# A change to a kernel

A Trainium2 kernel in Tile. Each change is traced through the code before it is run; then its result is given, and at the end why.

## The inputs

From the reference program:

~~~python
D_MODEL = 1024
BATCH = 1
SEQ = 256
DEPTH = 2
CHUNK = 64
D_A = 512
CONV_A_WIDTH = 31
D_B = 512
POOL_WINDOWS = (2, 4, 8, 16)
POOL_GROUPS = len(POOL_WINDOWS)
POOL_GROUP_DIM = D_B // POOL_GROUPS
D_MIX_EVEN = D_A + D_B
IN_EVEN = 2 * D_A + D_B
D_C = 512
CONV_C_WIDTH = 3
D_D = 512
SGU_BLOCK = 128
SGU_HEADS = 4
SGU_HEAD_DIM = D_D // SGU_HEADS
D_MIX_ODD = D_C + D_D
IN_ODD = 3 * D_C + 2 * D_D
D_FF_DENSE = 2816
N_EXPERTS = 8
TOP_K = 2
D_FF_EXPERT = 3584
ALPHA = (2 * DEPTH) ** 0.25
BETA = (8 * DEPTH) ** -0.25
LN_EPS = 1e-5
N_EVEN = (DEPTH + 1) // 2
N_ODD = DEPTH // 2
kernel_name = "hybrid_conv_pool_shortconv_sgu_moe_deepnorm"
~~~

The reference program's inputs, by name, type and shape:

~~~text
x: float32 [1, 256, 1024]
even_w_in: float32 [1, 1024, 1536]
even_conv_a_w: float32 [1, 31, 512]
even_conv_a_b: float32 [1, 512]
even_norm_a_g: float32 [1, 512]
even_norm_a_b: float32 [1, 512]
even_pool_w: float32 [1, 4, 128, 128]
even_pool_scale: float32 [1, 512]
even_w_out: float32 [1, 1024, 1024]
even_ln1_g: float32 [1, 1024]
even_ln1_b: float32 [1, 1024]
even_ffn_w_gate: float32 [1, 1024, 2816]
even_ffn_w_up: float32 [1, 1024, 2816]
even_ffn_w_down: float32 [1, 2816, 1024]
even_ln2_g: float32 [1, 1024]
even_ln2_b: float32 [1, 1024]
odd_w_in: float32 [1, 1024, 2560]
odd_conv_c_w: float32 [1, 3, 512]
odd_sgu_norm_g: float32 [1, 512]
odd_sgu_norm_b: float32 [1, 512]
odd_sgu_w: float32 [1, 4, 128, 128]
odd_sgu_b: float32 [1, 4, 128]
odd_w_out: float32 [1, 1024, 1024]
odd_ln1_g: float32 [1, 1024]
odd_ln1_b: float32 [1, 1024]
odd_router: float32 [1, 1024, 8]
odd_moe_w_gate: float32 [1, 8, 1024, 3584]
odd_moe_w_up: float32 [1, 8, 1024, 3584]
odd_moe_w_down: float32 [1, 8, 3584, 1024]
odd_ln2_g: float32 [1, 1024]
odd_ln2_b: float32 [1, 1024]
~~~

## The kernel

This version passes the check below. Parts that the changes do not touch are left out, as marked.

~~~python
from collections import deque
from contextlib import ExitStack
import concourse.bass as bass
import concourse.tile as tile
from concourse import mybir
from concourse._compat import with_exitstack
F32 = mybir.dt.float32
F32R = mybir.dt.float32r
I32 = mybir.dt.int32
U32 = mybir.dt.uint32
AF = mybir.ActivationFunctionType
OP = mybir.AluOpType
AX = mybir.AxisListType
PSUM = bass.MemoryType.PSUM
P = 128
T = 256
D = 1024
DB = D // P
FF = 2816
FE = 3584
NE = 8
ALPHA = 4.0 ** 0.25
EPS = 1e-5
WIN_TAPS = 31
E_TAPS = 6
LNS = ("even_ln1", "even_ln2", "odd_ln1")
RSQRT_SEED = 0x5F3759DF
HI_BUFS, LO_BUFS = 6, 5
LOOK_HI, LOOK_LO = 4, 3
# ... lines 30 to 36 stand in the diff
AHEAD = {"ft": (0, 50), "fd": (20, 24), "fa": (2, 17), "fc": (3, 48), "fe": (7, 50), "fb": (8, 56), "f0": (9, 16), "f1": (10, 60)}
IN_HI, IN_LO = (15, 16, 17), (18, 19)
TAIL, TAIL_HI, TAIL_LO = 12, 2, 1
RANK_AT = 1
FILL = (5, 2, 5, 4)
PUMPS = (9, 9, 10, 6, 10)
PLAIN_B, PLAIN_Y = 0, 1
HOLD_EARLY, HOLD_FF = 1, 9
CUT_FF, CUT_GATE = 3, 6
FIRST_CUT = 1
WARM = (6, 0, 0)
FAST1, HI1, LO1 = True, 5, 4
ZL = (1, 3)
TURN_AT = (6, 6)
CAPS = (64, 160, 128, 128, 64, 64, 64, 64)
STARTS = ((0, 0), (2, 2), (1, 6), (6, 4), (4, 6), (5, 8), (3, 10), (7, 12))
FBLOCKS = ((0, 1024), (1024, 1024), (2048, 1024), (3072, 512))
class Halves:
    def __init__(self, tiles):
        self.tiles = tiles
    def __getitem__(self, at):
        p, k, f = at
        if isinstance(k, int):
            return self.tiles[k // 4][p, k % 4, f]
        q = k.start // 4
        return self.tiles[q][p, k.start - 4 * q:k.stop - 4 * q, f]
@with_exitstack
def tile_trunk(ctx: ExitStack, tc: tile.TileContext, a: dict, out: bass.AP, caps=CAPS, starts=STARTS,
               stop=None, dump=None):
    nc = tc.nc
    te, ve, se, pe_, sy = nc.tensor, nc.vector, nc.scalar, nc.gpsimd, nc.sync
    ctx.enter_context(tc.manual_schedule())
    consts = ctx.enter_context(tc.tile_pool(name="consts", bufs=1))
    rawp = ctx.enter_context(tc.tile_pool(name="rawp", bufs=RAW_BUFS))
    hip = ctx.enter_context(tc.tile_pool(name="hip", bufs=HI_BUFS))
    lop = ctx.enter_context(tc.tile_pool(name="lop", bufs=LO_BUFS))
    tok = ctx.enter_context(tc.tile_pool(name="tok", bufs=1))
    small = ctx.enter_context(tc.tile_pool(name="small", bufs=4))
    early = ExitStack()
    fx = ctx.enter_context(tc.tile_pool(name="fx", bufs=1, side="right"))
    big = early.enter_context(tc.tile_pool(name="big", bufs=1))
    lnp = early.enter_context(tc.tile_pool(name="lnp", bufs=1))
    psum = ctx.enter_context(tc.tile_pool(name="psum", bufs=4, space=PSUM))
    def bank(tag="mm"):
        return psum.tile([P, 512], F32, name=tag, tag=tag)
    def mm(o, lhsT, rhs, start, stop):
        te.matmul(o, lhsT, rhs, start=start, stop=stop)
    chunks, slot_pools = [], {"ra": rawp}
    raws, his, los, ahead = {}, {}, {}, {}
    state = {"use": 0}
    def cols_chunk(w, c0):
        chunks.append((lambda: w[:, c0:c0 + 256].rearrange("(k p) f -> p k f", p=P), DB, 256))
    def rows_chunk(w, r0):
        chunks.append((lambda: w[r0:r0 + 256, :].rearrange("(k p) f -> p k f", p=P), 2, D))
    def block_chunk(w, r0, c0):
        chunks.append((lambda: w[r0:r0 + 512, c0:c0 + 512].rearrange("(k p) f -> p k f", p=P), 4, 512))
    def raw_half(n):
        c, h = divmod(n, 2)
        src, k, f = chunks[c]
        if c in ahead and ahead[c] in ("whi", "wlo"):
            if c not in raws:
                pool = hip if ahead[c] == "whi" else lop
                raws[c] = [pool.tile([P, k // 2, f], F32, name=ahead[c]) for _ in range(2)]
                for i, r in enumerate(raws[c]):
                    sy.dma_start(r, src()[:, i * k // 2:(i + 1) * k // 2, :])
            return raws[c][h]
        if c not in raws:
            tag = ahead.get(c, "raw")
            raws[c] = slot_pools[tag[:2]].tile([P, k, f], F32, name="raw", tag=tag)
            v = src()
            if c < FIRST_CUT:
                for i in range(2):
                    sy.dma_start(raws[c][:, :, i * P:(i + 1) * P], v[:, :, i * P:(i + 1) * P])
            elif c < len(chunks) - LAST_CUT:
                sy.dma_start(raws[c], v)
            else:
                for i in range(2):
                    sy.dma_start(raws[c][:, i * k // 2:(i + 1) * k // 2, :], v[:, i * k // 2:(i + 1) * k // 2, :])
        return raws[c][:, :, h * P:(h + 1) * P] if k == DB else raws[c][:, h * k // 2:(h + 1) * k // 2, :]
    spare = []
    made = {"hi": 0, "lo": 0}
    plain = set()
    def prep(hi_to, lo_to):
        hi_to, lo_to = (min(v, 2 * len(chunks) - 1) for v in (hi_to, lo_to))
        while made["hi"] <= hi_to:
            n = made["hi"]
            made["hi"] += 1
            r = raw_half(n)
            if n not in his and n not in plain:
                his[n] = hip.tile(list(r.shape), F32R, name="whi")
                se.activation(his[n], r, AF.Copy)
        while made["lo"] <= lo_to:
            n = made["lo"]
            made["lo"] += 1
            if n not in los and n not in plain:
                r = raw_half(n)
                los[n] = lop.tile(list(r.shape), F32R, name="wlo")
                ve.tensor_tensor(los[n], r, his[n].bitcast(F32), op=OP.subtract)
    def spare_half():
        if not spare:
            two = rawp.tile([P, 2, D], F32R, name="held", tag="raw")
            spare.extend((two[:, 0, :], two[:, 1, :]))
        return spare.pop(0)
    def hold(n):
        r = raw_half(n)
        for d in (his, los):
            if n not in d:
                d[n] = spare_half().rearrange("p (k f) -> p k f", k=r.shape[1])
                if d is his:
                    se.activation(his[n], r, AF.Copy)
                else:
                    ve.tensor_tensor(los[n], r, his[n].bitcast(F32), op=OP.subtract)
    def use(count=1):
        n = state["use"]
        state["use"] = n + count
        if count == 1:
            end = n > 2 * len(chunks) - TAIL
            prep(n + (TAIL_HI if end else LOOK_HI), n + (TAIL_LO if end else LOOK_LO))
# ... lines 155 to 157 left out
    def use_plain():
        n = state["use"]
        state["use"] = n + 1
        prep(n + LOOK_HI, n + LOOK_LO)
        return raw_half(n)
# ... lines 163 to 165 left out
    mg, mu, md = a["odd_moe_w_gate"][0], a["odd_moe_w_up"][0], a["odd_moe_w_down"][0]
# ... lines 167 to 194 left out
    for c in range(max(c1 for _, c1 in AHEAD.values())):
        if c in IN_HI + IN_LO:
            continue
        tag = min((v[0], t) for t, v in held_by.items() if t == "raw" or AHEAD[t][0] <= c < AHEAD[t][1])[1]
# ... lines 199 to 203 left out
    for n, g in enumerate(passes):
# ... lines 205 to 221 left out
    def expert(p, w, r0, nr, c0, ncol):
        def src():
            if p and p not in eid_reg:
                eid_reg[p] = sy.value_load(ctli[0:1, p:p + 1], min_val=0, max_val=NE - 1)
            if p == 0:
                v = w[0, r0:r0 + nr, c0:c0 + ncol]
            else:
                v = w[bass.ds(eid_reg[p], 1), r0:r0 + nr, c0:c0 + ncol].rearrange("o r f -> (o r) f")
            return v.rearrange("(k p) f -> p k f", p=P)
        chunks.append((src, nr // P, ncol))
    for what, p, f in plan:
        f0, nf = FBLOCKS[f]
        for h in range(nf // 256):
            if not any(n == P for _, n in _blocks(caps[p])):
                plain.update((2 * len(chunks), 2 * len(chunks) + 1))
            if what == "d":
                expert(p, md, f0 + h * 256, 256, 0, D)
            else:
                rows = D * 256 // nf
                expert(p, mg if what == "g" else mu, h * rows, rows, f0, nf)
# ... lines 242 to 244 left out
    def stay_warm(n, w, m=None):
        m = w[:, 0:512] if m is None else m
        b = bank("acc") if n else None
        for _ in range(n):
            mm(b[:, :m.shape[1]], w[:, 0:P], m, True, True)
    ev = ctx.enter_context(ExitStack())
    evp = ev.enter_context(tc.tile_pool(name="evp", bufs=1))
# ... lines 252 to 259 left out
    X = tok.tile([P, 2, D], F32, name="tok")
    for t in range(2):
        sy.dma_start(X[:, t, :], x_in[t * P:(t + 1) * P, :])
    ones = consts.tile([P, P], F32)
    ve.memset(ones, 1.0)
    ident = consts.tile([P, P], F32)
    ve.memset(ident, 1.0)
    pe_.affine_select(ident, ident, pattern=[[1, P]], compare_op=OP.is_equal, fill=0.0, base=0,
# ... lines 268 to 270 left out
    pe_.affine_select(upper, ones, pattern=[[1, P]], compare_op=OP.is_gt, fill=0.0, base=0,
                      channel_multiplier=-1)
    def bcast(src, n):
        return bass.AP(tensor=src.tensor, offset=src.offset, ap=[[0, P], [1, n]])
    def row_bcast(pool, src, n, name, tag=None):
        t = pool.tile([P, n], F32, name=name, tag=tag or name)
        pe_.dma_start(t, bcast(src, n))
# ... lines 278 to 284 left out
    def load_vecs():
        b = bank()
        te.transpose(b[:, 0:28], vrow, ident[:28, :28])
        te.transpose(b[:, 128:252], crow, ident[:124, :124])
        se.activation(vecs, b[:, 0:28], AF.Copy)
        se.activation(convw, b[:, 128:252], AF.Copy)
    def load_gains():
        b = bank("acc")
        te.transpose(b[:, 0:48], lrow, ident[:48, :48])
        se.activation(lnv, b[:, 0:48], AF.Copy)
    def split_T(src, dst, t):
        for q in range(2):
            b = bank()
            for k in range(4):
                te.transpose(b[:, k * P:(k + 1) * P], src[:, (4 * q + k) * P:(4 * q + k + 1) * P], ident)
# ... lines 300 to 302 left out
    def gained_T(dst, t, q, ln):
        bs = [bank("acc" if t else "mm") for _ in range(2)]
        for k in range(4):
            c = 4 * q + k
            o = bs[k // 2][:, k % 2 * P:(k % 2 + 1) * P]
            if t in quick:
                mm(o, X[:, t, c * P:(c + 1) * P], quick[t][0], True, True)
            else:
                te.transpose(o, X[:, t, c * P:(c + 1) * P], ident)
        for k in range(4):
            c = 4 * q + k
            o = bs[k // 2][:, k % 2 * P:(k % 2 + 1) * P]
            g, b = (lnv[:, 16 * LNS.index(ln) + i + c:][:, :1] for i in (0, 8))
            if k < 2:
                se.activation(dst[:, k, :], o, AF.Identity, scale=g, bias=b)
            else:
                ve.tensor_scalar(dst[:, k, :], o, g, b, op0=OP.mult, op1=OP.add)
    def turn_split(dst, ln):
        cs = {}
        def turn(t, q, part):
            h = dst[:, 4 * q:4 * q + 4, t * P:(t + 1) * P]
            if part == 0:
                cs[t, q] = evac[0][:, 512 * q:512 * (q + 1)].rearrange("p (k f) -> p k f", k=4)
                gained_T(cs[t, q], t, q, ln)
                se.activation(h, cs[t, q], AF.Copy)
# ... lines 328 to 331 left out
    def ws_tile(w, xT, b=None, t=None):
        wh, wl = w
        if b is None:
            b = bank()
# ... lines 336 to 338 left out
        for k in range(DB):
# ... lines 340 to 342 left out
            if k < DB - 1:
                mm(o, wh[:, k, :], x_, k == 0, False)
                mm(ol, wl[:, k, :], xl, False, False)
            else:
                mm(ol, wl[:, k, :], xl, False, False)
                mm(o, wh[:, k, :], x_, False, True)
        return b
    evac = []
    def combine(b, o=None):
        c = evac[0][:, 1024 + T * (evac[1] % 2):][:, 0:T]
        se.activation(c, b[:, T:], AF.Copy)
# ... lines 354 to 356 left out
        ve.tensor_tensor(o, b[:, :T], c, op=OP.add)
        return o
    def wm(o, lh, ll, wh, wl, start, stop):
        mm(o, lh, wh, start, False)
        mm(o, ll, wh, False, False)
        mm(o, lh, wl, False, stop)
    def split(dst_hi, dst_lo, y, scale=None):
        if scale is None:
            se.activation(dst_hi, y, AF.Copy)
            ve.tensor_tensor(dst_lo, y, dst_hi.bitcast(F32), op=OP.subtract)
        else:
            se.activation(dst_hi, y, AF.Copy, scale=scale)
            ve.scalar_tensor_tensor(dst_lo, y, scale, dst_hi.bitcast(F32), op0=OP.mult, op1=OP.subtract)
    def rstd_of(v):
        n = v.shape[1]
        def new(name):
            return small.tile([P, n], F32, name=f"{name}{n}", bufs=4 if n == 1 else 2)
        def times(y, h):
            u = new("ln_u")
            if n == 1:
                ve.tensor_scalar(u, y, y, h, op0=OP.mult, op1=OP.mult)
            else:
                ve.tensor_tensor(u, y, y, op=OP.mult)
                ve.tensor_tensor(u, u, h, op=OP.mult)
            return u
        e, y = new("ln_v"), new("ln_y")
        ve.tensor_scalar(e, v, EPS, None, op0=OP.add)
        ve.tensor_scalar(y.bitcast(I32), e.bitcast(I32), -0.5, float(RSQRT_SEED), op0=OP.mult, op1=OP.add)
        h = [new("ln_h") for _ in range(2)]
        for a_, f in zip(h, (-0.5, -1.6875)):
            ve.tensor_scalar(a_, e, f, None, op0=OP.mult)
        u, t, z, r = times(y, h[0]), new("ln_t"), new("ln_z"), new("ln_y")
        ve.scalar_tensor_tensor(t, u, 5.0 / 3.0, u, op0=OP.add, op1=OP.mult)
        ve.scalar_tensor_tensor(z, t, 1.25, y, op0=OP.add, op1=OP.mult)
        ve.scalar_tensor_tensor(r, times(z, h[1]), 2.25, z, op0=OP.add, op1=OP.mult)
        return r
    def aggregate(st):
        mv = small.tile([P, 2], F32, name="ln_mv", bufs=2)
        ve.bn_aggr(mv, st)
        return mv
    def half(h):
        return slice(h * 512, (h + 1) * 512)
    def stats(parts):
        st = small.tile([P, len(parts), 6], F32, name="ln_st")
        for i, s in enumerate(parts):
            ve.bn_stats(st[:, i, :], s)
        return aggregate(st)
    def residual(xres, acc, t, h, st):
        s = slice(h * 512, (h + 1) * 512)
        ve.scalar_tensor_tensor(xres[:, t, s], xres[:, t, s], ALPHA, acc, op0=OP.mult, op1=OP.add)
        ve.bn_stats(st[:, h, :], xres[:, t, s])
    quick = {}
    def unit(t, st, fast):
        r = X[:, t, :]
        quick.pop(t, None)
        mv = aggregate(st)
        off = small.tile([P, 1], F32, name="ln_off", bufs=2)
        if fast:
            ve.tensor_scalar(off, mv[:, 0:1], -1.0, None, op0=OP.mult)
            for h in range(2):
                s = slice(h * 512, (h + 1) * 512)
                se.activation(r[:, s], r[:, s], AF.Identity, bias=off)
            rs = rstd_of(mv[:, 1:2])
            diag = lnp.tile([P, P], F32, name="rstds", bufs=2)
            ve.tensor_scalar(diag, ident, rs, None, op0=OP.mult)
            quick[t] = diag, rs
            return
        rs = rstd_of(mv[:, 1:2])
        ve.tensor_scalar(off, mv[:, 0:1], rs, -1.0, op0=OP.mult, op1=OP.mult)
        for h in range(2):
            s = slice(h * 512, (h + 1) * 512)
            se.activation(r[:, s], r[:, s], AF.Identity, scale=rs, bias=off)
    def level(t):
        if t in quick:
            for h in range(2):
                r = X[:, t, half(h)]
                se.activation(r, r, AF.Copy, scale=quick[t][1])
    def affine(gb, t, h):
        r = X[:, t, half(h)]
        ve.tensor_tensor(r, r, gb[0][:, half(h)], op=OP.mult)
        ve.tensor_tensor(r, r, gb[1][:, half(h)], op=OP.add)
    def gains(which, rows):
        for i, w in enumerate(("_g", "_b")):
            pe_.dma_start(rows[:, i, :], bcast(a[which + w][0], D))
        return rows[:, 0, :], rows[:, 1, :]
    def residual_ln(acc, lhs, ws, which, turn, nxt, more, last=False):
        sts = [small.tile([P, 2, 6], F32, name="ln_st") for _ in range(2)]
# ... lines 444 to 446 left out
        def rows(t, upto):
            while left[t] and len(left[t]) > 2 * len(ws) - upto:
                h, i = left[t].pop(0)
                s = half(h)
                lh, ll = lhs(i, t)
                wm(acc[t][h], lh, ll, ws[i][0][:, 0, s], ws[i][1][:, 0, s], False, i == len(ws) - 1)
        rows(0, 8)
        rows(1, 8 if last else TURN_AT[0])
        for h in range(2):
            residual(X, acc[0][h], 0, h, sts[0])
        unit(0, sts[0], not last)
        residual(X, acc[1][0], 1, 0, sts[1])
        if last:
            residual(X, acc[1][1], 1, 1, sts[1])
# ... lines 461 to 465 left out
        if not last:
            residual(X, acc[1][1], 1, 1, sts[1])
        turn(0, 1, 1)
        at = state["use"]
        prep(state["use"] + (more if last or not FAST1 else HI1), made["lo"] - 1)
        unit(1, sts[1], FAST1 and not last)
        prep(state["use"] + more, state["use"] + (0 if last else more - 1 if not FAST1 else LO1))
# ... lines 473 to 489 left out
    def out_proj(yT, hook=None, plain_y=None):
        acc = [[bank("acc") for _ in range(2)] for _ in range(2)]
# ... lines 492 to 494 left out
        for i in range(4):
            w = use() if plain_y is None else use_plain()
            for t in range(2):
                if plain_y is None:
                    lh, ll = lhs(i, t)
                for h in range(2):
                    s = slice(h * 512, (h + 1) * 512)
                    if plain_y is not None:
                        mm(acc[t][h], plain_y[:, i, t * P:(t + 1) * P], w[:, 0, s], i == 0, False)
                        continue
                    wm(acc[t][h], lh, ll, w[0][:, 0, s], w[1][:, 0, s], i == 0, False)
            if hook is not None:
                hook(i)
        return acc, lambda i, t: lhs(4 + i, t), use(4)
    raw_half(0)
    raw_half(2)
    sy.dma_start(crow, a["even_conv_a_w"][0].rearrange("k (j p) -> (k j) p", p=P))
    for i, n in enumerate(names):
        sy.dma_start(vrow[4 * i:4 * i + 4, :], a[n][0].rearrange("(j p) -> j p", p=P))
    sy.dma_start(vrow[16:28, :], a["odd_conv_c_w"][0].rearrange("k (j p) -> (k j) p", p=P))
    m0 = evp.tile([P, 4, T], F32, name="m0")
    m1 = evp.tile([P, 4, P], F32, name="m1")
    ramp = evp.tile([P, 4, 16], F32, name="ramp", tag="prod", bufs=3)
# ... lines 518 to 524 left out
    xT = big.tile([P, DB, 2 * T], F32R, name="big")
    for t in range(2):
        split_T(X[:, t, :], xT, t)
# ... lines 528 to 530 left out
    sy.dma_start(gw, a["even_pool_w"][0].rearrange("g c d -> c g d"))
    for i, n in enumerate(n + w for n in LNS for w in ("_g", "_b")):
        sy.dma_start(lrow[8 * i:8 * i + 8, :], a[n][0].rearrange("(j p) -> j p", p=P))
# ... lines 534 to 563 left out
    held = [fx.tile([P, n, P], F32, name="diag", tag=tag) for n, tag in ((16, "ft"), (4 * E_TAPS - 16, "fd"))]
# ... lines 565 to 603 left out
    bs = [bank("acc") for _ in range(2)]
# ... lines 605 to 622 left out
    bs = [bank("acc") for _ in range(2)]
# ... lines 624 to 630 left out
    bs = [bank("acc") for _ in range(2)]
# ... lines 632 to 643 left out
    def conv_norm(i):
# ... lines 645 to 648 left out
        bs = []
# ... lines 650 to 653 left out
        mv = small.tile([P, 2, 2], F32, name="ln_mv2", bufs=1)
        for t, b in enumerate(bs):
            st = small.tile([P, 1, 6], F32, name="ln_st1", bufs=2)
            ve.bn_stats(st[:, 0, :], b)
            ve.bn_aggr(mv[:, t, :], st)
        rs = rstd_of(mv[:, :, 1])
# ... lines 660 to 664 left out
    def conv_out(q):
# ... lines 666 to 670 left out
        for jj in range(2):
            j = 2 * q + jj
            s = evp.tile([P, T], F32, name="prod", bufs=3)
            se.activation(s, b[:, jj * T:(jj + 1) * T], AF.Silu, scale=vec("even_norm_a_g", j),
                          bias=vec("even_norm_a_b", j))
# ... lines 676 to 712 left out
        ve.tensor_tensor(s, s, sg, op=OP.mult)
# ... lines 714 to 723 left out
    acc, lhs, ws = out_proj(yT, hook, yb if PLAIN_Y else None)
    ev.close()
    fe = ctx.enter_context(tc.tile_pool(name="fe", bufs=1, side="right"))
    evac.append(fe.tile([P, 2048], F32, name="evac", tag="fe"))
# ... lines 728 to 736 left out
    acc = [[bank("acc") for _ in range(2)] for _ in range(2)]
# ... lines 738 to 755 left out
    fy = ctx.enter_context(tc.tile_pool(name="fy", bufs=1, side="right"))
# ... lines 757 to 759 left out
    fc = fy.tile([P, 4, 512], F32, name="fc")
# ... lines 761 to 783 left out
    def gate_norm(t):
        mv = stats([vd[:, t, :]])
        rs = rstd_of(mv[:, 1:2])
# ... lines 787 to 789 left out
    residual_ln(acc, ff_lhs, ws, "even_ln2", turn_split(x2T, "even_ln2"), gate_rows, 4 + 3)
    evac[0] = fx.tile([P, 2048], F32, name="evac2", tag="fd")
    gb = gains("even_ln2", fe.tile([P, 2, D], F32, name="rows2", tag="fe"))
    if dumped("x2", early):
        return
    b = bank()
    for h in range(4):
        te.transpose(b[:, h * P:(h + 1) * P], sw[:, h, :], ident)
    se.activation(fb[:, 1024:1536], b, AF.Copy)
    yT = big.tile([P, DB, 2 * T], F32R, name="big")
    uT = fa[:, 1, :].rearrange("p (j t) -> p j t", j=4)
    for pair in range(2):
        for h in range(2):
            w = use()
# ... lines 804 to 808 left out
    for pair in range(2):
        for h in range(2):
            w = use()
            combine(ws_tile(w, x2T), vT[:, 2 * pair + h, :])
    for n in range(2):
        b = bank()
        for h in range(4):
            mm(b[:, h * P:(h + 1) * P], vd[:, n, h * P:(h + 1) * P], swT[:, h, :], True, True)
        s = fc[:, 3, :]
        ve.tensor_tensor(s, b, sbs, op=OP.add)
# ... lines 819 to 824 left out
    for pair in range(2):
        for h in range(2):
            w = use()
# ... lines 828 to 832 left out
            for k in (1, 2):
                ve.scalar_tensor_tensor(vT[:, j, :], gc[:, k:k + T], vecs[:, 16 + 4 * k + j:17 + 4 * k + j],
                                        vT[:, j, :], op0=OP.mult, op1=OP.add)
            affine(gb, pair, h)
    for pair in range(2):
        for h in range(2):
            w = use()
# ... lines 840 to 843 left out
    rt = lnp.tile([P, DB, NE], F32, name="rt")
    pe_.dma_start(rt, a["odd_router"][0].rearrange("(k p) e -> p k e", p=P))
    tri = [[0, 2], [1, NE]]
    iota_e2 = consts.tile([P, 2, NE], F32)
    pe_.iota(iota_e2, pattern=tri, base=0, channel_multiplier=0, allow_small_or_imprecise_dtypes=True)
    vals = consts.tile([P, 6, NE], F32)
    pe_.iota(vals[:, 4, :], pattern=[[1, NE]], base=0, channel_multiplier=0, allow_small_or_imprecise_dtypes=True)
    iota_p = consts.tile([P, NE, NE], F32)
    pe_.iota(iota_p, pattern=[[1, NE], [0, NE]], base=0, channel_multiplier=0,
             allow_small_or_imprecise_dtypes=True)
    keyofs = consts.tile([P, NE], F32)
    pe_.iota(keyofs, pattern=[[-1, NE]], base=NE - 1, channel_multiplier=0,
             allow_small_or_imprecise_dtypes=True)
    ve.memset(keyofs[:, 0:1], 65536.0)
    capt = consts.tile([P, NE], F32)
    for p in range(NE):
        ve.memset(capt[:, p:p + 1], float(caps[p]))
    slots = {}
# ... lines 862 to 865 left out
        slots[base, n] = t_
    def cst(shape, name, dt=F32):
        return consts.tile(shape, dt, name=name)
    m8, idx, idf = cst([P, 2, NE], "m8"), cst([P, 2, NE], "idx", U32), cst([P, 2, NE], "idf")
    xrT = []
    def logits_T(t, q, part):
        if part == 0:
            if not xrT:
                two = big.tile([P, 2, DB, P], F32, name="xrt", tag="big")
                xrT.extend(two[:, i] for i in range(2))
            gained_T(xrT[t][:, 4 * q:4 * q + 4, :], t, q, "odd_ln1")
    def logits(t, part):
        if part:
            return
        b = bank()
        for k in range(DB):
            mm(b[:, :NE], xrT[t][:, k, :], rt[:, k, :], k == 0, k == DB - 1)
        ve.max(m8[:, t, :], b[:, :NE])
        ve.max_index(idx[:, t, :], m8[:, t, :], b[:, :NE])
    se.activation(warm, warm, AF.Exp)
    acc, lhs, ws = out_proj(yT)
    gb = gains("odd_ln1", fx.tile([P, 2, D], F32, name="rows", tag="fd"))
    residual_ln(acc, lhs, ws, "odd_ln1", logits_T, logits, 4, True)
# ... lines 889 to 892 left out
    e1, e2, sel = cst([P, 2, NE], "e1"), cst([P, 2, NE], "e2"), cst([P, 2, NE], "sel")
    ve.tensor_tensor(e1, iota_e2, idf[:, :, 0:1].to_broadcast([P, 2, NE]), op=OP.is_equal)
    ve.tensor_tensor(e2, iota_e2, idf[:, :, 1:2].to_broadcast([P, 2, NE]), op=OP.is_equal)
    ve.tensor_tensor(sel, e1, e2, op=OP.add)
    sm = cst([P, 4, 2], "sm")
    ve.tensor_tensor(sm[:, 0, :], m8[:, :, 1], m8[:, :, 0], op=OP.subtract)
    se.activation(sm[:, 1, :], sm[:, 0, :], AF.Exp)
    se.activation(warm, sm[:, 1, 0:1], AF.Silu)
    b = bank()
    mm(b[:, 0:8], upper, sel[:, 0, :], True, True)
    mm(b[:, 8:16], upper, sel[:, 1, :], True, False)
    mm(b[:, 8:16], ones, sel[:, 0, :], False, True)
    bc = bank()
    mm(bc[:, 0:8], ones, sel[:, 0, :], True, False)
    mm(bc[:, 0:8], ones, sel[:, 1, :], False, True)
    stay_warm(WAIT[3], ws[-1][0][:, 0, :])
    s1, cnt = vals[:, 0:2, :], vals[:, 5, :]
    ve.scalar_tensor_tensor(s1, b[:, 0:16].rearrange("p (t e) -> p t e", t=2), 1.0, sel, op0=OP.add,
                            op1=OP.mult)
    gates = vals[:, 2:4, :]
    def gating():
        ve.tensor_scalar(sm[:, 2, :], sm[:, 1, :], 1.0, None, op0=OP.add)
        ve.reciprocal(sm[:, 2, :], sm[:, 2, :])
        ve.tensor_tensor(sm[:, 3, :], sm[:, 1, :], sm[:, 2, :], op=OP.mult)
        ve.tensor_tensor(e1, e1, sm[:, 2, :, None].to_broadcast([P, 2, NE]), op=OP.mult)
        ve.tensor_tensor(e2, e2, sm[:, 3, :, None].to_broadcast([P, 2, NE]), op=OP.mult)
        ve.tensor_tensor(gates, e1, e2, op=OP.add)
        ve.tensor_copy(cnt, bc[:, 0:8])
    mop = ctx.enter_context(tc.tile_pool(name="mop", bufs=2, reuse_waits="tile"))
# ... lines 922 to 944 left out
    def drain():
        while events or due:
            tick()
    def step(kept=0):
        tick(kept)
        n = state["use"]
        return use(), raw_half(n)
    valsP = cst([P, 6, NE], "valsP")
    s1P, gateP = valsP[:, 0:2, :], valsP[:, 2:4, :]
    oh = cst([P, NE, NE], "oh")
    sq = [P, NE, NE]
    ctli = cst([P, NE + 1], "ctli", I32)
    def ranking():
        key, rank = cst([P, NE], "key"), cst([P, NE], "rank")
        ve.scalar_tensor_tensor(key, cnt, 8.0, keyofs, op0=OP.mult, op1=OP.add)
        c = mop.tile([P, 6, NE, NE], F32, name="bypos", tag="mh", bufs=2)
        ve.tensor_tensor(c[:, 0], key[:, None, :].to_broadcast(sq), key[:, :, None].to_broadcast(sq), op=OP.is_gt)
        ve.tensor_reduce(rank, c[:, 0], axis=AX.X, op=OP.add)
        ve.tensor_tensor(oh, iota_p, rank[:, None, :].to_broadcast(sq), op=OP.is_equal)
        ve.tensor_tensor(c, oh[:, None, :, :].to_broadcast([P, 6, NE, NE]),
                         vals[:, :, None, :].to_broadcast([P, 6, NE, NE]), op=OP.mult)
        ve.tensor_reduce(valsP, c, axis=AX.X, op=OP.add)
        ve.tensor_tensor(key, valsP[:, 5, :], capt, op=OP.is_gt)
        ve.tensor_copy(ctli[:, 0:NE], valsP[:, 4, :])
        ve.tensor_reduce(ctli[:, NE:NE + 1], key, axis=AX.X, op=OP.max)
    blocks = [_blocks(c) for c in caps]
    Xg, Sg = {}, {}
    many = {}
    def nth(what):
        many[what] = many.get(what, -1) + 1
# ... lines 975 to 984 left out
    def slot64(i):
        if i % 4 == 0:
            return own()[:, 0:512].rearrange("p (k s) -> p k s", s=64)
        if "f1" not in many:
            many["f1"] = fx.tile([P, 3, DB, 64], F32, name="f1k", tag="f1")
        return many["f1"][:, i % 4 - 1]
    def own():
        if "fe" not in many:
            many["fe"] = fe.tile([P, 2048], F32, name="fek", tag="fe")
        return many["fe"]
    def picked(wide):
        i = nth(wide)
        if not wide:
            return slot64(i - 1) if i else mop.tile([P, DB, 64], F32, name="xg0", tag="xgw", bufs=1)
        return mop.tile([P, DB, 2 * P], F32R, name="xgw", bufs=1) if i % 2 else \
            fx.tile([P, DB, 2 * P], F32R, name="xgw2", tag="f0")
    def taker(p, wide):
        i = nth(("sgT", wide))
        if p in (0, last):
            return mop.tile([P, T], F32R if wide else F32, name="sgT", bufs=1)
        if not wide:
            return own()[:, 512 + T * (i % 6):][:, 0:T]
        return keep(fy, "fa")[:, 2:4, :].rearrange("p a (k s) -> p (a k) s", s=T)[:, i % 4, :]
    def plain_picked(xg, q, b):
        se.activation(xg[:, 4 * q:4 * q + 4, 0:b.shape[2]], b, AF.Copy)
    def first_picked(xg, q, b):
        for k in range(4):
            c = 4 * q + k
            g_, b_ = (lnv[:, 16 * LNS.index("odd_ln1") + i + c:][:, :1] for i in (0, 8))
            if k < 2:
                se.activation(xg[:, c, :], b[:, k, :], AF.Identity, scale=g_, bias=b_)
            else:
                ve.tensor_scalar(xg[:, c, :], b[:, k, :], g_, b_, op0=OP.mult, op1=OP.add)
    def gather(p, bi):
        base, n = blocks[p][bi]
        it, wide = slots[base, n], n == P
        S = mop.tile([P, 2, P], F32, name="S", bufs=2)
        sv = s1P if p else s1
# ... lines 1023 to 1025 left out
        if p == last:
            G = mop.tile([P, 2, P], F32, name="S", bufs=2)
# ... lines 1028 to 1031 left out
        def pick(q):
            b = bank()
            take()
            for k in range(4):
                for t in range(2):
                    mm(b[:, k * n:(k + 1) * n], X[:, t, (4 * q + k) * P:(4 * q + k + 1) * P], S[:, t, 0:n],
                       t == 0, t == 1)
            ks = slice(4 * q, 4 * q + 4)
# ... lines 1040 to 1044 left out
        def flip():
            b = bank()
            take()
            for t in range(2):
                te.transpose(b[:, t * P:(t + 1) * P], G[:, t, :], ident)
            o = Sg[p, bi] = taker(p, wide)
            frees(se.activation, o.bitcast(F32) if p == last else o, b[:, :T], AF.Copy)
# ... lines 1052 to 1056 left out
    sgate, mh = {}, {}
    def late():
        if "fd" not in many:
            many["fd"] = fx.tile([P, 2048], F32, name="fdk", tag="fd")
# ... lines 1061 to 1075 left out
    def project(what, p, f):
# ... lines 1077 to 1079 left out
        bs = []
        def sums(bi):
            if not bs:
                bs.extend([bank() for _ in range(nf // 512 if n == P else 1)] for _, n in blocks[p])
                take(n_banks)
            return bs[bi]
        def wide_mm(h, bi, w, raw):
            for j in range(kb):
                k = kb * h + j
                l = Xg[p, bi][:, k, :]
                for c, b in enumerate(sums(bi)):
                    s = slice(512 * c, 512 * c + 512)
                    wm(b, l[:, 0:P], l[:, P:2 * P], w[0][:, j, s], w[1][:, j, s], k == 0, k == DB - 1)
        def narrow_mm(h, bi, w, raw):
            for j in range(kb):
                k = kb * h + j
                for c in range(2):
                    mm(sums(bi)[0][64 * c:64 * c + 64, 0:half_f], Xg[p, bi][:, k, :],
                       raw[:, j, half_f * c:half_f * (c + 1)], k == 0, k == DB - 1)
        def slim_mm(h, bi, w, raw):
            for j in range(kb):
                k = kb * h + j
                for c in range(2):
                    at = 64 * (k % 2) + 32 * c
                    mm(sums(bi)[0][at:at + 32, 0:half_f], Xg[p, bi][:, k, 0:32],
                       raw[:, j, half_f * c:half_f * (c + 1)], k < 2, k >= DB - 2)
        over_halves(p, f, {P: wide_mm, 64: narrow_mm, 32: slim_mm}, n_banks)
        for bi, (base, n) in enumerate(blocks[p]):
            frees(shaped, p, f, what, bi, bs[bi] if n == P else [bs[bi][0][:, 0:half_f]], n=len(bs[bi]))
    def shaped(p, f, what, bi, vs):
        nf = FBLOCKS[f][1]
        wide, slim = blocks[p][bi][1] == P, blocks[p][bi][1] == 32
        if what == "g":
            if wide:
                s = row0(0, 2)[:, 0:nf]
            elif p == 0 or len(blocks[p]) > 1:
                s = mop.tile([P, 512], F32, name="sgate", bufs=1)
            else:
                s = row0(2 + nth("sgate") % 2)
            if not wide:
                s = s[0:64 if slim else P, 0:nf // 2]
            sgate[p, f, bi] = s
            if slim:
                v = vs[0]
                se.activation(s, v[64:P], AF.Copy)
                ve.tensor_tensor(s, v[0:64], s, op=OP.add)
                vs = [s]
            for i, v in enumerate(vs):
                n = v.shape[1]
                se.activation(s[:, n * i:n * (i + 1)], v, AF.Silu)
            return
        s = sgate.pop((p, f, bi))
        if slim:
            v = vs[0]
            for i in range(nf // 2 // T):
                t, c = own()[0:64, 512 + 5 * T * i:][:, 0:T], slice(T * i, T * (i + 1))
                se.activation(t, v[64:P, c], AF.Copy)
                ve.tensor_tensor(t, v[0:64, c], t, op=OP.add)
                ve.tensor_tensor(s[:, c], t, s[:, c], op=OP.mult)
        else:
            for i, v in enumerate(vs):
                c = slice(v.shape[1] * i, v.shape[1] * (i + 1))
                ve.tensor_tensor(s[:, c], v, s[:, c], op=OP.mult)
        mh.setdefault((p, f), {})[bi] = []
        for i in range(len(vs)):
            c = slice(vs[i].shape[1] * i, vs[i].shape[1] * (i + 1))
            later(TURNED_AT + i, turned, p, f, bi, s[:, c], banks=1)
    def turned(p, f, bi, s):
        b = bank()
        take()
        m, n = s.shape
        for k in range(n // P):
            te.transpose(b[:, k * m:(k + 1) * m], s[:, k * P:(k + 1) * P], ident[:m, :m])
        frees(parted if blocks[p][bi][1] == P else copied, p, f, bi, b[:, 0:n // P * m])
    def parted(p, f, bi, v):
        y = mop.tile([P, 4, 2 * P], F32R, name="mh", bufs=2)
        split(y[:, :, 0:P], y[:, :, P:2 * P], v.rearrange("p (k s) -> p k s", k=4))
        mh[p, f][bi].append(y)
    def copied(p, f, bi, v):
        if p:
            y = part_of(fy, "fb", 4, [512], F32)
        else:
            y = mop.tile([P, 512], F32, name="mh0", tag="mh", bufs=2) if f < starts[1][1] else row0(2 + f % 2)
# ... lines 1163 to 1166 left out
    def down(p, f):
        nf = FBLOCKS[f][1]
        for bi, (_, n) in enumerate(blocks[p]):
# ... lines 1170 to 1173 left out
        n_banks = sum((2 if n == P else 1) * spill[bi] for bi, (_, n) in enumerate(blocks[p]))
        new = [bi for bi in range(len(spill)) if f == 0 or spill[bi]]
        def sums(bi):
            if new:
                for i in new:
                    n = blocks[p][i][1]
                    macc[p, i] = [bank("mm" if spill[i] else "acc")[:, 0:256 if n == 32 else 512]
# ... lines 1181 to 1186 left out
        def wide_mm(j, bi, w, raw):
            l = rows[bi][j // 4][:, j % 4, :]
            for h in range(2):
                s = slice(h * 512, (h + 1) * 512)
                wm(sums(bi)[h], l[:, 0:P], l[:, P:2 * P], w[0][:, 0, s], w[1][:, 0, s], *ends_of(bi, j))
        def narrow_mm(j, bi, w, raw):
# ... lines 1193 to 1195 left out
            for c in range(P // n):
                mm(sums(bi)[0][n * c:n * c + n, :], rows[bi][0][:, at:at + n], raw[:, 0, 8 * n * c:8 * n * (c + 1)],
# ... lines 1198 to 1204 left out
        if f == NFB - 1:
# ... lines 1206 to 1210 left out
            if p == max((n0, i, q) for i, (q, n0) in enumerate(starts) if n0 == dict(starts)[p])[2]:
# ... lines 1212 to 1215 left out
        at = max(clock["n"] + 2, clock["free"])
# ... lines 1217 to 1228 left out
    def spilled(p, f, bi, banks):
        if f == 0:
            ysum[p, bi] = [part_of(fy, "fc", 4, [512], F32)[:, 0:b.shape[1]] for b in banks]
        for y, b in zip(ysum[p, bi], banks):
            if f == 0:
                ve.tensor_copy(y, b)
            else:
                ve.tensor_tensor(y, y, b, op=OP.add)
    parts = {}
    def settle(p, bi, h):
        y = (ysum if spills[p][bi] else macc)[p, bi][h]
        hi, lo = (keep(fy, "fa")[:, i, :] for i in range(2))
        split(hi, lo, y)
        parts[p, bi, h] = hi, lo
    def settled(p, bi):
# ... lines 1244 to 1246 left out
        b = macc[p, bi][0]
        y = parts[p, bi] = part_of(fy, "fc", 4, [512], F32)[:, 0:b.shape[1]]
        se.activation(y, b, AF.Copy)
    def gate(p, t):
        return gates[:, t, 0:1] if p == 0 else gateP[:, t, p:p + 1]
    def scatter(p, bi, t, h):
        b = bank()
        take()
        for i, y in enumerate(parts[p, bi, h]):
            mm(b, Sg[p, bi][:, t * P:(t + 1) * P], y, i == 0, i == 1)
        frees(taken, p, t, half(h), b)
    def scatter_few(p, bi, t, i):
        n = blocks[p][bi][1]
        for h in range(2):
            b, c = bank(), 64 // n * h + i
            take()
            r, b = slice(n * c, n * c + n), b[:, 0:8 * n]
            mm(b, Sg[p, bi][r, t * P:(t + 1) * P], parts[p, bi][r, :], True, True)
            frees(taken, p, t, slice(8 * n * c, 8 * n * c + 8 * n), b)
    def taken(p, t, s, b):
        r = total[0][:, t, s]
        ve.scalar_tensor_tensor(r, b, gate(p, t), r, op0=OP.mult, op1=OP.add)
    gathers = {}
    at = len(plan)
    for n, p in sorted([(plan.index(("g", p, 0)), p) for p, n0 in starts if n0], reverse=True):
        at = min(at, n - 1)
        for bi in reversed(range(len(blocks[p]))):
            at -= 1
            gathers[plan[at]] = (p, bi)
    total_at = plan.index(("d", starts[0][0], NFB - 1)) - 3
    flip = gather(0, 0)
    gating()
    prep(state["use"] + FILL[0], state["use"] + FILL[1])
    drain()
    for t in range(2):
        for h in range(2):
            affine(gb, t, h)
    later(4, flip)
    prep(state["use"] + FILL[2], state["use"] + FILL[3])
    total = []
    def start_total():
        total.append(fx.tile([P, 2, D], F32, name="total", tag="ft"))
# ... lines 1289 to 1334 stand in the diff
        take(0 if t else 1)
        mm(F[t, h], ident, total[0][:, t, half(h)], True, False)
    end = len(plan) - len(passes[-1])
    for n, item in enumerate(plan):
        if n == RANK_AT:
            later(4, ranking)
        if n == total_at:
# ... lines 1342 to 1352 stand in the diff
                    later(d, carry, t, h, banks=0 if t else 1)
        if n >= end:
            drain()
        if n == len(plan) - 1:
            for (t, h), d in CARRY.items():
                if d >= 4:
                    later(d - 3, carry, t, h, banks=0 if t else 1)
        if item[0] == "d":
            down(*item[1:])
        else:
            project(*item)
    drain()
    lnf = mop.tile([P, 2, D], F32, name="lnf", tag="xgw", bufs=1)
    for i, n in enumerate(("odd_ln2_g", "odd_ln2_b")):
        pe_.dma_start(lnf[:, i, :], bcast(a[n][0], D))
    for bi in range(len(blocks[last])):
        if spills[last][bi]:
            spilled(last, NFB - 1, bi, macc[last, bi])
        else:
            n = len(macc[last, bi])
            ysum[last, bi] = [row0(i) for i in range(n)]
            if n == 1:
                y, b = ysum[last, bi][0], macc[last, bi][0]
                se.activation(y[0:64], b[0:64], AF.Copy)
                ve.tensor_copy(y[64:P], b[64:P])
            else:
                se.activation(ysum[last, bi][0], macc[last, bi][0], AF.Copy)
                ve.tensor_copy(ysum[last, bi][1], macc[last, bi][1])
    for t in range(2):
        for h in range(2):
            nb = len(blocks[last])
            for bi in range(nb):
                if (t, h) not in F:
                    F[t, h] = bank()
                y, r = (ysum[last, bi][h], slice(0, P)) if blocks[last][bi][1] == P else \
# ... lines 1388 to 1414 stand in the diff
        "even_pool_scale", "even_w_out", "even_ln1_g", "even_ln1_b", "even_ffn_w_gate", "even_ffn_w_up",
        "even_ffn_w_down", "even_ln2_g", "even_ln2_b", "odd_w_in", "odd_conv_c_w", "odd_sgu_norm_g",
        "odd_sgu_norm_b", "odd_sgu_w", "odd_sgu_b", "odd_w_out", "odd_ln1_g", "odd_ln1_b", "odd_router",
        "odd_moe_w_gate", "odd_moe_w_up", "odd_moe_w_down", "odd_ln2_g", "odd_ln2_b"]
def kernel(**inputs):
    import numpy as _np
    import concourse.bacc as _bacc
    from concourse.bass_utils import run_bass_kernel_spmd as _run
    nc = _bacc.Bacc("TRN2", target_bir_lowering=False, num_devices=1)
    arrays, args = {}, {}
    for name in _INS:
        v = _np.ascontiguousarray(inputs[name])
        arrays[f"in_{name}"] = v
        args[name] = nc.dram_tensor(f"in_{name}", v.shape, mybir.dt.from_np(v.dtype), kind="ExternalInput").ap()
    o = nc.dram_tensor("out_0", (1, T, D), F32, kind="ExternalOutput").ap()
    with tile.TileContext(nc) as tc:
        tile_trunk(tc, args, o)
    r = _run(nc, [arrays], core_ids=[0])
    return r.results[0]["out_0"]
~~~

## The check

Each version is built for the chip and then run in the instruction-level simulator with its race detector on. The run must end, and the outputs must be finite and agree with the reference within bounds. A version can fail by a data race, a semaphore race, a deadlock, NaN or inf, wrong values, a read of memory that it has not written, or a refusal by the build. The simulator fills memory that was never written with NaN and refuses most reads of bytes that still belong to an earlier tile. Tile gives a tile its slot at its first write; tiles of one tag take their slots in the order in which the code first writes them, while other ready work may be reordered; a deadlock over slots is found when the kernel is built.

## Change 1, to the kernel above

~~~diff
--- before.py
+++ after.py
@@ -30,7 +30,6 @@
 RAW_BUFS = 8
 WAIT = (6, 12, 6, 2)
 CARRY = {(1, 0): 1, (1, 1): 2, (0, 0): 3, (0, 1): 3}
-IF_AT = 7
 CARRY_AT = 1
 TURNED_AT = 3
 LAST_CUT = 2
@@ -1289,46 +1288,6 @@
         for i in range(4):
             t, s = i // 2, slice(i % 2 * 512, (i % 2 + 1) * 512)
             later(1 + 3 * i, pe_.tensor_scalar, total[0][:, t, s], X[:, t, s], ALPHA, None, OP.mult)
-    def over_capacity():
-        R = total[0]
-        flag = nc.values_load(ctli[0:1, NE:NE + 1], min_val=0, max_val=1)
-        with tc.If(flag > 0):
-            capE, over = cst([P, NE], "capE"), cst([P, 2, NE], "over")
-            c = small.tile([P, NE, NE], F32, name="bypos", bufs=1)
-            ve.tensor_tensor(c, oh, capt[:, :, None].to_broadcast(sq), op=OP.mult)
-            ve.tensor_reduce(capE, c.rearrange("p a e -> p e a"), axis=AX.X, op=OP.add)
-            for t in range(2):
-                ve.tensor_tensor(over[:, t, :], s1[:, t, :], capE, op=OP.is_gt)
-            ve.tensor_tensor(over, over, gates, op=OP.mult)
-            xf = fx.tile([P, DB, T], F32, name="xf", tag="f0")
-            for t in range(2):
-                for q in range(2):
-                    b = bank()
-                    for k in range(4):
-                        te.transpose(b[:, k * P:(k + 1) * P], X[:, t, (4 * q + k) * P:(4 * q + k + 1) * P], ident)
-                    se.activation(xf[:, 4 * q:4 * q + 4, t * P:(t + 1) * P], b.rearrange("p (k f) -> p k f", k=4),
-                                  AF.Copy)
-            for e in range(NE):
-                with tc.For_i(0, FE, P) as f0:
-                    wgu = fy.tile([P, 2, DB, P], F32, name="fbgu", tag="fc")
-                    for i, w in enumerate((mg, mu)):
-                        sy.dma_start(wgu[:, i], w[e][:, bass.ds(f0, P)].rearrange("(k p) f -> p k f", p=P))
-                    wdt = fx.tile([P, D], F32, name="fbd", tag="f1")
-                    sy.dma_start(wdt, md[e][bass.ds(f0, P), :])
-                    bs = [bank(), bank()]
-                    for i in range(2):
-                        for k in range(DB):
-                            mm(bs[i][:, :T], wgu[:, i, k, :], xf[:, k, :], k == 0, k == DB - 1)
-                    s = mop.tile([P, 512], F32, name="fbh", tag="sgate", bufs=1)[:, 0:T]
-                    se.activation(s, bs[0][:, :T], AF.Silu)
-                    ve.tensor_tensor(s, s, bs[1][:, :T], op=OP.mult)
-                    for t in range(2):
-                        for h in range(2):
-                            sl = slice(h * 512, (h + 1) * 512)
-                            b = bank()
-                            mm(b, s[:, t * P:(t + 1) * P], wdt[:, sl], True, True)
-                            ve.scalar_tensor_tensor(R[:, t, sl], b, over[:, t, e:e + 1], R[:, t, sl], op0=OP.mult,
-                                                    op1=OP.add)
     F = {}
     def carry(t, h):
         F[t, h] = bank("acc" if t else "mm")
@@ -1342,11 +1301,6 @@
             start_total()
         if item in gathers:
             later(1, gather, *gathers[item])
-        if n == end - IF_AT:
-            drain()
-            for c in range(made["hi"] // 2, state["use"] // 2 + RAW_BUFS):
-                raw_half(2 * c)
-            over_capacity()
         if n == end - CARRY_AT:
             for (t, h), d in CARRY.items():
                 if d < 4:
@@ -1388,27 +1342,70 @@
                     (ysum[last, bi][0], slice(64 * h, 64 * h + 64))
                 mm(F[t, h], Sg[last, bi][r, t * P:(t + 1) * P].bitcast(F32), y[r],
                    bi == 0 and (t, h) not in CARRY, bi == nb - 1)
-    mv = small.tile([P, 2, 2], F32, name="ln_mv2", bufs=1)
-    less = small.tile([P, 2], F32, name="ln_less", bufs=1)
-    y = total[0]
-    for t in range(2):
-        st = small.tile([P, 2, 6], F32, name="ln_st")
-        for h in range(2):
-            if (t, h) not in CARRY:
-                ve.tensor_tensor(y[:, t, half(h)], F[t, h], y[:, t, half(h)], op=OP.add)
-                F[t, h] = y[:, t, half(h)]
-            ve.bn_stats(st[:, h, :], F[t, h])
-        ve.bn_aggr(mv[:, t, :], st)
-        ve.tensor_scalar(less[:, t:t + 1], mv[:, t, 0:1], -1.0, None, op0=OP.mult)
-        for h in range(2):
-            se.activation(y[:, t, half(h)], F[t, h], AF.Identity, bias=less[:, t:t + 1])
-    rs = rstd_of(mv[:, :, 1])
-    for t in range(2):
-        for h in range(2):
-            r = y[:, t, half(h)]
-            ve.scalar_tensor_tensor(r, r, rs[:, t:t + 1], lnf[:, 0, half(h)], op0=OP.mult, op1=OP.mult)
-            ve.tensor_tensor(r, r, lnf[:, 1, half(h)], op=OP.add)
-            sy.dma_start(out[0][t * P:(t + 1) * P, half(h)], r)
+    def final_norm(src):
+        y = total[0]
+        mv = small.tile([P, 2, 2], F32, name="ln_mv2", bufs=1)
+        less = small.tile([P, 2], F32, name="ln_less", bufs=1)
+        for t in range(2):
+            st = small.tile([P, 2, 6], F32, name="ln_st")
+            for h in range(2):
+                ve.bn_stats(st[:, h, :], src[t, h])
+            ve.bn_aggr(mv[:, t, :], st)
+            ve.tensor_scalar(less[:, t:t + 1], mv[:, t, 0:1], -1.0, None, op0=OP.mult)
+            for h in range(2):
+                se.activation(y[:, t, half(h)], src[t, h], AF.Identity, bias=less[:, t:t + 1])
+        rs = rstd_of(mv[:, :, 1])
+        for t in range(2):
+            for h in range(2):
+                r = y[:, t, half(h)]
+                ve.scalar_tensor_tensor(r, r, rs[:, t:t + 1], lnf[:, 0, half(h)], op0=OP.mult, op1=OP.mult)
+                ve.tensor_tensor(r, r, lnf[:, 1, half(h)], op=OP.add)
+                sy.dma_start(out[0][t * P:(t + 1) * P, half(h)], r)
+    def over_capacity():
+        flag = nc.values_load(ctli[0:1, NE:NE + 1], min_val=0, max_val=1)
+        with tc.If(flag > 0):
+            capE, over = cst([P, NE], "capE"), cst([P, 2, NE], "over")
+            c = small.tile([P, NE, NE], F32, name="bypos", bufs=1)
+            ve.tensor_tensor(c, oh, capt[:, :, None].to_broadcast(sq), op=OP.mult)
+            ve.tensor_reduce(capE, c.rearrange("p a e -> p e a"), axis=AX.X, op=OP.add)
+            for t in range(2):
+                ve.tensor_tensor(over[:, t, :], s1[:, t, :], capE, op=OP.is_gt)
+            ve.tensor_tensor(over, over, gates, op=OP.mult)
+            xf = fx.tile([P, DB, T], F32, name="xf", tag="f0")
+            for t in range(2):
+                for q in range(2):
+                    b = bank("acc")
+                    for k in range(4):
+                        te.transpose(b[:, k * P:(k + 1) * P], X[:, t, (4 * q + k) * P:(4 * q + k + 1) * P], ident)
+                    se.activation(xf[:, 4 * q:4 * q + 4, t * P:(t + 1) * P], b.rearrange("p (k f) -> p k f", k=4),
+                                  AF.Copy)
+            for e in range(NE):
+                with tc.For_i(0, FE, P) as f0:
+                    wgu = fy.tile([P, 2, DB, P], F32, name="fbgu", tag="fc")
+                    for i, w in enumerate((mg, mu)):
+                        sy.dma_start(wgu[:, i], w[e][:, bass.ds(f0, P)].rearrange("(k p) f -> p k f", p=P))
+                    wdt = fx.tile([P, D], F32, name="fbd", tag="f1")
+                    sy.dma_start(wdt, md[e][bass.ds(f0, P), :])
+                    gu = bank().rearrange("p (i t) -> p i t", i=2)
+                    for i in range(2):
+                        for k in range(DB):
+                            mm(gu[:, i, :], wgu[:, i, k, :], xf[:, k, :], k == 0, k == DB - 1)
+                    s = mop.tile([P, 512], F32, name="fbh", tag="sgate", bufs=1)[:, 0:T]
+                    se.activation(s, gu[:, 0, :], AF.Silu)
+                    ve.tensor_tensor(s, s, gu[:, 1, :], op=OP.mult)
+                    for t in range(2):
+                        for h in range(2):
+                            sl = slice(h * 512, (h + 1) * 512)
+                            b = bank()
+                            mm(b, s[:, t * P:(t + 1) * P], wdt[:, sl], True, True)
+                            ve.scalar_tensor_tensor(R[:, t, sl], b, over[:, t, e:e + 1], R[:, t, sl], op0=OP.mult,
+                                                    op1=OP.add)
+            final_norm({(t, h): R[:, t, half(h)] for t in range(2) for h in range(2)})
+    R = fe.tile([P, 2, D], F32, name="redo", tag="fe")
+    final_norm(F)
+    for (t, h), b in F.items():
+        se.activation(R[:, t, half(h)], b, AF.Copy)
+    over_capacity()
 def _blocks(c):
     return [(i, P) for i in range(0, c - P + 1, P)] + ([(c - c % P, c % P)] if c % P else [])
 _INS = ["x", "even_w_in", "even_conv_a_w", "even_conv_a_b", "even_norm_a_g", "even_norm_a_b", "even_pool_w",
~~~

### Trace

1. The diff in order.
 - `IF_AT = 7` goes.
 - The old `over_capacity` goes. It added into `R = total[0]` and used `bank()` for transposes and two banks for gate and up.
 - The plan loop loses `if n == end - IF_AT`: a `drain()`, a `raw_half` prefetch and the call.
 - The open-coded last norm becomes `final_norm(src)`, with `ln_mv2`, `ln_less`, `ln_st`, `total[0]`, `lnf` and the DMA to `out`.
 - `over_capacity` returns after it. It now uses `bank("acc")` for `xf`, one bank `gu` for gate and up, and ends with a second `final_norm`.
 - New tile `R`: `fe`, tag `fe`, [128, 2, 1024] F32. `final_norm(F)` runs, four copies F→R follow, then the call.

2. Names. Does anything read a name before it is bound? `R` is a free variable of `over_capacity`, assigned by `R = fe.tile(...)` before the only printed call. `lnf` is made just after the last `drain()`, and `total` is filled by `start_total`. `oh`, `capt`, `s1`, `gates` and `ctli` are consts tiles, written before the loop or by `gating` and `ranking`. `ranking` is queued at plan item 1 and has run by the final `drain()`. No unbound name in the printed lines.

3. Keys of `F`. The old code had a branch for `(t, h) not in CARRY`; `final_norm` has none. `CARRY` names (1,0), (1,1), (0,0), (0,1), all with d < 4, so all four go through `carry`, which opens each bank with `mm(F[t, h], ident, total[0][...], True, False)`. The dropped branch never ran. F therefore holds the whole residual plus expert sum: banks 0 and 1 of it on tag `mm` (t = 0), two on tag `acc` (t = 1). The last matmul per F carries stop at `bi == nb - 1`.

4. The removed drain. Does later code need its effect? Its events were run early, before the conditional. Afterwards the loop runs `tick` by the usual clock, and `if n >= end: drain()` still precedes the last pass. `carry` is queued at `end - 1`. The helper bodies `tick` and `take` are left out. The removed `raw_half` calls only issued loads early; `prep` calls `raw_half(n)` itself before each split, so every chunk is still loaded before it is read. In the plan loop, tiles of the raw tags are still first written in chunk order.

5. `total[0]` before the carry. Previously the conditional added overflow into it between accumulations. Now `carry` reads it without that term, and the term is added into R later. R = F, then `R += b * over[:, t, e]`, so the sum has the same terms once each. For a token within capacity `over` is zero through `is_gt`.

6. Slot `fe`. [128, 2, 1024] F32 is 2·1024·4 = 8192 bytes per partition; `fek` is [128, 2048] F32, also 8192, so the tag does not grow. Are readers of `fek` left after R's first write? `own()` serves narrow `Sg` of passes other than `last`, `slot64` and the slim sums. All those sit inside the plan loop or the final `drain()`. `taker` sends `last` to mop's `sgT`. All reads precede R in program order, so the release can come.

7. F's life. `final_norm(F)`: t = 0, `bn_stats` on F[0,0] and F[0,1], aggregate, then two activations from PSUM to `y`; t = 1 the same. Then `se.activation(R[...], b, AF.Copy)` over four banks. Could ScalarE read a bank while VectorE does? Each t's activations need `less[:, t]`, which follows both `bn_stats` of that t. The copies come after these on ScalarE, whose queue the Trainium skill (PSUM page) describes as strict FIFO. So no bank is read by both engines at once. Writers of the banks, the `mm` calls, are ordered by the tile dependency.

8. Banks inside the conditional. `xf` takes four `acc` tiles in turn; four slots exist and the F holders on `acc` are released after the R copies, which precede the branch. Per trip the loop takes one `gu` and four product banks on `mm`: five tiles over four slots. Each earlier one has its readers (Silu, multiply, or the VectorE add) before the fifth is written, and none of those readers waits on the fifth. No cycle over slots.

9. `gu` with two groups in one bank. Width is 2·256·4 = 2048 bytes, exactly one bank. i = 0: k = 0 starts, k = 7 stops. i = 1: k = 0 starts and clears the written bits of the whole bank. Does group 0 lose its sums? The Trainium skill on PSUM says `first_mm` clears bits and not data, and group 0 has no later matmul. Columns 0–255 stay. Both reads follow all 16 matmuls in program order, and the bank-level tracker orders PE against ScalarE and then VectorE. The product has one PSUM input and `s` from SBUF, legal.

10. Other slots in the conditional. `xf` is 8·256·4 = 8192 bytes on `f0`; `wgu` 8192 on `fc`; `wdt` 4096 on `f1`, below f1k's 6144; `fbh` on `sgate`, 2048. These are the shapes of the old block. Their last readers all lie before the end of the plan and its closing matmuls, earlier than the branch. `X` is still the tile of pool `tok`, which has one tag, and the last printed write to it is `affine` before the plan.

11. Second `final_norm`. `y = total[0]` is overwritten while the first output DMAs may still read it. The inner activation writes the same range that the outer `sy.dma_start(out..., r)` reads, so it waits on that DMA. Can the two writes to `out` race? The Trainium skill's DMA page says a full completion count means the data landed. The inner DMA of (t, h) needs the inner `y`, which needed that count for the same (t, h). The two writes of each half are therefore ordered even if nothing tracks DRAM.

12. `ln_mv2` and `ln_less` with `bufs=1` are asked for again. Their first readers (the `tensor_scalar` into `less`, `rstd_of`, the four activations) are all issued before the branch and wait on nothing inside it. `conv_norm`'s `ln_mv2` is [128, 2, 2] too. `lnf` on `xgw` is read outside and inside; nothing asks for `xgw` after it. The slot closes without a wait on a later tile.

13. `values_load` of `ctli[0:1, NE:NE + 1]` reads an I32 written by `ranking`, as a flag 0 or 1. When the branch is not taken, `out` already holds the first norm. When taken, it is replaced by the norm of R.

14. Forecast. Nothing certain was found. The riskiest new access is the repeated write of `out` from the reused `total[0]`, closed by the inner activation's wait on the outer DMA's read of `y`; next is the R copy in slot `fe`, closed by `fek`'s last readers lying in the drained plan. What remains open is the left-out event clock without its drain, and waits that cross the end of the conditional. The version should pass.

Verdict before the run: it passes the check (chance of passing: 82 in 100).

### Result

The version passed the check.

## Why change 1 passed

A near version deadlocked:

~~~text
DeadlockException: Deadlock detected!
Tile mm_9202 (needed by I-9185, BassTileLoopBlock from kernel.py::1387) is waiting for a slot of tag 'mm' (without tag= or offset=, a tile's tag is its name) of pool 'psum' (bufs=4); only 2 of that tag's slots are held (by mm_9043, mm_9045), but this control-flow block can't start until as many are free as its body uses.
If the tiles on a line above must be live at the same time, raise bufs= for their tag or give some of them another tag.
  line 1428, in kernel: with tile.TileContext(nc) as tc:
~~~

From that version to this one:

~~~diff
--- before.py
+++ after.py
@@ -1365,8 +1365,4 @@
         flag = nc.values_load(ctli[0:1, NE:NE + 1], min_val=0, max_val=1)
         with tc.If(flag > 0):
-            R = fe.tile([P, 2, D], F32, name="redo", tag="fe")
-            for t in range(2):
-                for h in range(2):
-                    se.activation(R[:, t, half(h)], F[t, h], AF.Copy)
             capE, over = cst([P, NE], "capE"), cst([P, 2, NE], "over")
             c = small.tile([P, NE, NE], F32, name="bypos", bufs=1)
@@ -1406,5 +1402,8 @@
                                                     op1=OP.add)
             final_norm({(t, h): R[:, t, half(h)] for t in range(2) for h in range(2)})
+    R = fe.tile([P, 2, D], F32, name="redo", tag="fe")
     final_norm(F)
+    for (t, h), b in F.items():
+        se.activation(R[:, t, half(h)], b, AF.Copy)
     over_capacity()
 def _blocks(c):
~~~

The likeliest break was the slots of tag `mm` at the loop inside the conditional. `carry` opens `F[t, h] = bank("acc" if t else "mm")`, so F[0,0] and F[0,1] hold two of the four `mm` slots. A trip of `tc.For_i(0, FE, P)` asks for five `mm` tiles, `gu` and four product banks.

The rule is in the message: a control-flow block "can't start until as many are free as its body uses". In the near version the copies `se.activation(R[:, t, half(h)], F[t, h], AF.Copy)` stood inside `tc.If`. F was therefore still read inside the conditional, and at the `BassTileLoopBlock` two slots were held by `mm_9043` and `mm_9045`, likely those two F banks. Two free slots were too few. That their release could not come inside the conditional is likely, not stated.

Here `for (t, h), b in F.items():` copies all four banks before `over_capacity()`, and nothing inside reads F. Both `mm` and both `acc` holders can be released before the block. The copies sit after `final_norm(F)` on ScalarE, behind activations that wait for both `bn_stats` of their t, so the two engines do not read one bank together. That the branch was taken is not shown, so its arithmetic is not shown to have run.

On a chip. No chip run of this version is shown, and a pass in the simulator leaves that open.

The trace in hindsight. Steps 3, 7 and 8 carry the outcome, but incompletely. Step 8 says the "F holders on `acc` are released after the R copies, which precede the branch", the right reason, yet applies it to `acc` alone. For `mm` it counts "five tiles over four slots" and argues from readers within a trip, leaving out the two F banks that step 3 placed on `mm` and the message's block rule. The count of five is right. Step 6 is loose in one place: `taker` has `if p in (0, last)`, so pass 0 as well as `last` goes to mop's `sgT` and not to `own()`; its conclusion stands. Step 14 ranks the rewrite of `out` and the slot `fe` as the riskiest points and does not name the `mm` slots.

Steps 4, 6 and 10 lean on left-out lines: `tick` and `take`. The pass settles that removing the early `drain()` and reusing `fe` build and run. It does not settle the taken branch.

To carry over. When a conditional or loop is moved to where PSUM tiles are still live, count, for each block in it, the slots of each tag held by outer tiles that this block does not itself use, and, if these leave fewer slots than the block's body uses, check that their last reader stands before the outermost block; in the near version it stood before the loop but inside the conditional.
